# A change to a kernel

A Trainium2 kernel in Tile. Each change is traced through the code before it is run; then its result is given, and at the end why.

## The reference

~~~python
import jax, jax.numpy as jnp
from jax import lax
import numpy as np
D_MODEL = 1024
BATCH = 1
SEQ = 256
DEPTH = 2
MIX_WIDTH = D_MODEL
SGU_CHUNK = 128
SGU_WIDTH = MIX_WIDTH // 2
SGU_GROUPS = 4
SGU_GROUP_DIM = SGU_WIDTH // SGU_GROUPS
ATT_WIDTH = MIX_WIDTH - SGU_WIDTH
ATT_HEAD_DIM = 64
ATT_HEADS = ATT_WIDTH // ATT_HEAD_DIM
IDX_HEADS = 4
IDX_HEAD_DIM = 64
TOPK_MAX = 256
ROPE_THETA = 500000.0
ROPE_FRACTION = 4
D_FF = 2816
Q_BLOCK = 128
RMS_EPS = 1e-6
N_MOD = 9
OFF_SGU_U = 0
OFF_SGU_V = OFF_SGU_U + SGU_WIDTH
OFF_Q = OFF_SGU_V + SGU_WIDTH
OFF_K = OFF_Q + ATT_WIDTH
OFF_V = OFF_K + ATT_WIDTH
OFF_IQ = OFF_V + ATT_WIDTH
OFF_IK = OFF_IQ + IDX_HEADS * IDX_HEAD_DIM
OFF_IW = OFF_IK + IDX_HEAD_DIM
PROJ_WIDTH = OFF_IW + IDX_HEADS
kernel_name = "hymba_gmlp_dsa_macaron_adaln"
def rms_norm(x, g):
    xf = x.astype(jnp.float32)
    y = xf * lax.rsqrt(jnp.mean(xf * xf, axis=-1, keepdims=True) + RMS_EPS)
    return (y * g.astype(jnp.float32)).astype(x.dtype)
def modulate(h, shift, scale):
    return h * (1 + scale[:, None, :]) + shift[:, None, :]
def swiglu(h, w_in, w_out):
    g, u = jnp.split(h @ w_in, 2, axis=-1)
    return (jax.nn.silu(g) * u) @ w_out
def rope_tables(positions, rot_dim):
    inv_freq = ROPE_THETA ** (-jnp.arange(0, rot_dim, 2, dtype=jnp.float32) / rot_dim)
    ang = positions.astype(jnp.float32)[..., None] * inv_freq
    return jnp.cos(ang)[:, :, None, :], jnp.sin(ang)[:, :, None, :]
def partial_rope(x, cos, sin):
    half = cos.shape[-1]
    rot = 2 * half
    xr = x[..., :rot].astype(jnp.float32)
    x1, x2 = xr[..., :half], xr[..., half:]
    out = jnp.concatenate([x1 * cos - x2 * sin, x2 * cos + x1 * sin], axis=-1).astype(x.dtype)
    return jnp.concatenate([out, x[..., rot:]], axis=-1)
def chunked_sgu(u, v, w_s, b_s):
    B, S, _ = u.shape
    n_chunk = S // SGU_CHUNK
    v = v.reshape(B, n_chunk, SGU_CHUNK, SGU_GROUPS, SGU_GROUP_DIM)
    causal = jnp.tril(jnp.ones((SGU_CHUNK, SGU_CHUNK), dtype=bool))
    w = jnp.where(causal[None], w_s, 0).astype(v.dtype)
    mixed = jnp.einsum('gts,bnsgc->bntgc', w, v) + b_s.T[None, None, :, :, None].astype(v.dtype)
    return u * mixed.reshape(B, S, SGU_WIDTH)
def dsa_attention(q, k, v, qi, ki, wi):
    B, S = q.shape[0], q.shape[1]
    top_k = min(TOPK_MAX, S // 4)
    n_blk = S // Q_BLOCK
    def to_blocks(a):
        return a.reshape((B, n_blk, Q_BLOCK) + a.shape[2:]).swapaxes(0, 1)
    t_blocks = jnp.arange(S, dtype=jnp.int32).reshape(n_blk, Q_BLOCK)
    key_pos = jnp.arange(S, dtype=jnp.int32)
    ki_f = ki.astype(jnp.float32)
    scale = ATT_HEAD_DIM ** -0.5
    def one_block(args):
        qb, qib, wib, tb = args
        logits = jax.nn.relu(jnp.einsum('bqhd,bsd->bqhs', qib.astype(jnp.float32), ki_f))
        score = jnp.einsum('bqh,bqhs->bqs', wib.astype(jnp.float32), logits)
        causal = key_pos[None, :] <= tb[:, None]
        score = jnp.where(causal[None], score, -jnp.inf)
        _, idx = lax.top_k(score, top_k)
        valid = idx <= tb[None, :, None]
        kg = jax.vmap(lambda kb, ib: kb[ib])(k, idx)
        vg = jax.vmap(lambda vb, ib: vb[ib])(v, idx)
        s = jnp.einsum('bqhd,bqkhd->bhqk', qb, kg).astype(jnp.float32) * scale
        s = jnp.where(valid[:, None], s, -jnp.inf)
        p = jax.nn.softmax(s, axis=-1).astype(vg.dtype)
        return jnp.einsum('bhqk,bqkhd->bqhd', p, vg)
    out = lax.map(one_block, (to_blocks(q), to_blocks(qi), to_blocks(wi), t_blocks))
    return out.swapaxes(0, 1).reshape(B, S, ATT_WIDTH)
def token_mix(h, cos, sin, w_in, sgu_w, sgu_b, w_out):
    B, S, _ = h.shape
    p = h @ w_in
    u = jax.nn.gelu(p[..., OFF_SGU_U:OFF_SGU_V], approximate=False)
    va = jax.nn.gelu(p[..., OFF_SGU_V:OFF_Q], approximate=False)
    a_out = chunked_sgu(u, va, sgu_w, sgu_b)
    q = partial_rope(p[..., OFF_Q:OFF_K].reshape(B, S, ATT_HEADS, ATT_HEAD_DIM), cos, sin)
    k = partial_rope(p[..., OFF_K:OFF_V].reshape(B, S, ATT_HEADS, ATT_HEAD_DIM), cos, sin)
    v = p[..., OFF_V:OFF_IQ].reshape(B, S, ATT_HEADS, ATT_HEAD_DIM)
    qi = partial_rope(p[..., OFF_IQ:OFF_IK].reshape(B, S, IDX_HEADS, IDX_HEAD_DIM), cos, sin)
    ki = partial_rope(p[..., OFF_IK:OFF_IW][:, :, None, :], cos, sin)[:, :, 0, :]
    wi = p[..., OFF_IW:PROJ_WIDTH]
    b_out = dsa_attention(q, k, v, qi, ki, wi)
    return jnp.concatenate([a_out, b_out], axis=-1) @ w_out
def setup_inputs(seed: int = 0) -> dict:
    key = jax.random.key(seed)
    ks = jax.random.split(key, 24)
    f32 = jnp.float32
    L, D = DEPTH, D_MODEL
    def nrm(k, shape, scale):
        return jax.random.normal(k, shape, f32) * scale
    x = jax.random.normal(ks[0], (BATCH, SEQ, D), f32)
    c = jax.random.normal(ks[1], (BATCH, D), f32)
    positions = (jnp.arange(SEQ, dtype=jnp.int32)[None, :]
                 + jax.random.randint(ks[2], (BATCH, 1), 0, 4096, dtype=jnp.int32))
    return {
        "x": x,
        "c": c,
        "positions": positions,
        "ada_w": nrm(ks[3], (L, D, N_MOD * D), 0.5 * D ** -0.5),
        "ada_b": nrm(ks[4], (L, N_MOD * D), 0.01),
        "norm_ffn1": 1.0 + nrm(ks[5], (L, D), 0.02),
        "ffn1_w_in": nrm(ks[6], (L, D, 2 * D_FF), D ** -0.5),
        "ffn1_w_out": nrm(ks[7], (L, D_FF, D), D_FF ** -0.5),
        "norm_mix": 1.0 + nrm(ks[8], (L, D), 0.02),
        "mix_w_in": nrm(ks[9], (L, D, PROJ_WIDTH), D ** -0.5),
        "sgu_w": nrm(ks[10], (L, SGU_GROUPS, SGU_CHUNK, SGU_CHUNK), SGU_CHUNK ** -0.5),
        "sgu_b": 1.0 + nrm(ks[11], (L, SGU_GROUPS, SGU_CHUNK), 0.02),
        "mix_w_out": nrm(ks[12], (L, MIX_WIDTH, D), MIX_WIDTH ** -0.5),
        "norm_ffn2": 1.0 + nrm(ks[13], (L, D), 0.02),
        "ffn2_w_in": nrm(ks[14], (L, D, 2 * D_FF), D ** -0.5),
        "ffn2_w_out": nrm(ks[15], (L, D_FF, D), D_FF ** -0.5),
        "final_norm": 1.0 + nrm(ks[16], (D,), 0.02),
    }
def reference(x, c, positions, ada_w, ada_b, norm_ffn1, ffn1_w_in, ffn1_w_out,
              norm_mix, mix_w_in, sgu_w, sgu_b, mix_w_out,
              norm_ffn2, ffn2_w_in, ffn2_w_out, final_norm):
    cos, sin = rope_tables(positions, ATT_HEAD_DIM // ROPE_FRACTION)
    cos, sin = cos.astype(x.dtype), sin.astype(x.dtype)
    c_act = jax.nn.silu(c)
    for l in range(DEPTH):
        mod = c_act @ ada_w[l] + ada_b[l]
        sh1, sc1, g1, sh2, sc2, g2, sh3, sc3, g3 = jnp.split(mod, N_MOD, axis=-1)
        h = modulate(rms_norm(x, norm_ffn1[l]), sh1, sc1)
        x = x + 0.5 * g1[:, None, :] * swiglu(h, ffn1_w_in[l], ffn1_w_out[l])
        h = modulate(rms_norm(x, norm_mix[l]), sh2, sc2)
        x = x + g2[:, None, :] * token_mix(h, cos, sin, mix_w_in[l], sgu_w[l], sgu_b[l], mix_w_out[l])
        h = modulate(rms_norm(x, norm_ffn2[l]), sh3, sc3)
        x = x + 0.5 * g3[:, None, :] * swiglu(h, ffn2_w_in[l], ffn2_w_out[l])
    return rms_norm(x, final_norm)
_drawn_inputs = setup_inputs
def setup_inputs(seed=0):
    import zlib
    import numpy as np
    out = dict(_drawn_inputs(seed))
    spreads = {}
    factors = {'ada_b': 3.614,
     'norm_ffn1': 8.0,
     'norm_mix': 5.031,
     'sgu_b': 8.0,
     'norm_ffn2': 8.0,
     'final_norm': 2.866}
    for name, (base, spread) in spreads.items():
        noise = np.random.default_rng([zlib.crc32(name.encode()), seed]).standard_normal(out[name].shape)
        drawn = base * np.exp(spread * noise) if base else spread * noise
        out[name] = __import__('jax').numpy.asarray(drawn.astype(out[name].dtype))
    for name, factor in factors.items():
        out[name] = (out[name] * factor).astype(out[name].dtype)
    return out
~~~

## The kernel

This version passes the check below. Parts that the changes do not touch are left out, as marked.

~~~python
import math
from contextlib import ExitStack
import concourse.bass as bass
import concourse.tile as tile
from concourse import mybir
from concourse.masks import make_identity
from concourse._compat import with_exitstack
F32 = mybir.dt.float32
F32R = mybir.dt.float32r
I32 = mybir.dt.int32
AF = mybir.ActivationFunctionType
ALU = mybir.AluOpType
AX = mybir.AxisListType
P = 128
D = 1024
KD = D // P
DFF = 2816
KF = DFF // P
DEPTH = 2
EPS = 1e-6
NB = 11
LAG = 6
NRAW = 5
HOLD = 3
TAIL = 4
VX = 188
ADA_D = 4
D_EVP = 0
D_V = 0
D_V2 = 0
D_K = 0
D_Q = 0
D_SC = 12
TPA = 0
EV_D = 1
TR_D = 3
MA0 = 8
MA1 = 30
NG = 4
GW = D // NG
PEJ = 4
RED_ACT = 1
SCOL = 3
SPUMP = 0
FA0 = 20
FA1 = 66
NSRAW = 8
NV = 2
GAP = 0
# ... lines 50 to 54 left out
F0 = 14
F1 = 62
ADA0_ACT = 0
XN_ACT = 0
COL_D = 2
YH = 1
TRL = 5
XPOS = 2
WLEAD = 0
U_IT = 7
U_KT = 10
U_QT = 14
U_S = 16
U_PT = 21
U_PV = 25
U_SG = 18
U_SO = 21
U_TA = 23
U_EA = 23
U_V = 24
U_SC = 20
U_PE = 21
U_VA = 16
TKS = 2
U_KE = 9
U_QE = 12
PQ = 1
TOPK = 64
NEG = -3.0e38
TAKEN = -3.2e38
BIG = 1.0e30
INV_FREQ = [1.0, 0.1939227432012558, 0.03760603070259094, 0.007292664609849453,
# ... lines 87 to 89 left out
PI_IN = 3.1415925
@with_exitstack
def trunk(ctx, tc, x_in, c_in, pos_in, ada_w, ada_b, norm_ffn1, ffn1_w_in, ffn1_w_out,
# ... lines 93 to 95 left out
    V, S, G, T = nc.vector, nc.scalar, nc.gpsimd, nc.tensor
    ctx.enter_context(tc.manual_schedule())
    const = ctx.enter_context(tc.tile_pool(name="const", bufs=1))
    small = ctx.enter_context(tc.tile_pool(name="small", bufs=2))
    rawp = ctx.enter_context(tc.tile_pool(name="rawp", bufs=NRAW))
    hlp = ctx.enter_context(tc.tile_pool(name="hlp", bufs=NB))
    aap = ctx.enter_context(tc.tile_pool(name="aap", bufs=2))
    vecp = ctx.enter_context(tc.tile_pool(name="vecp", bufs=NV))
    accp = ctx.enter_context(tc.tile_pool(name="accp", bufs=6, space=bass.MemoryType.PSUM))
    tpp = ctx.enter_context(tc.tile_pool(name="tpp", bufs=2, space=bass.MemoryType.PSUM))
    def bcast_row(ap_row, n):
        return bass.AP(tensor=ap_row.tensor, offset=ap_row.offset, ap=[[0, P], [1, n]])
    ident = const.tile([P, P], F32, name="ident")
    make_identity(nc, ident)
    c_raw = const.tile([P, KD], F32, name="c_raw")
    nc.sync.dma_start(c_raw, c_in.rearrange("o (p j) -> (o p) j", p=P))
    ccol = const.tile([P, KD], F32, name="ccol")
    S.activation(ccol, c_raw, AF.Silu)
    negm = const.tile([P, 2 * P], F32, name="negm")
    V.memset(negm, 1.0)
    ones = const.tile([P, P], F32R, name="ones")
    V.tensor_copy(ones, negm[:, :P])
    mhalf = const.tile([P, 1], F32, name="mhalf")
    G.memset(mhalf, -0.5)
    def causal_mask():
        G.memset(negm, 0.0)
        G.affine_select(out=negm, in_=negm, pattern=[[-1, 2 * P]], compare_op=ALU.is_ge, fill=NEG,
                        base=P, channel_multiplier=1)
    posi = const.tile([P, 2], I32, name="posi")
    sbT = const.tile([P, DEPTH, 4], F32, name="sbT")
    cosT = const.tile([P, 2, 16], F32, name="cosT")
    sinT = const.tile([P, 2, 16], F32, name="sinT")
    def load_small():
        for b in range(2):
            G.dma_start(posi[:, b:b + 1], pos_in[:, b * P:(b + 1) * P].rearrange("o p -> p o"))
        for l in range(DEPTH):
            G.dma_start(sbT[:, l, :], sgu_b[l].rearrange("g t -> t g"))
    def rope_tables():
        posf = small.tile([P, 2], F32, name="posf", tag="posf")
        V.tensor_copy(posf, posi)
        yield
        invt = small.tile([P, 8], F32, name="invt", tag="invt")
# ... lines 138 to 140 left out
        ang = const.tile([P, 2, 8], F32, name="ang")
# ... lines 142 to 144 left out
        nf = const.tile([P, 2, 8], F32, name="nf")
        ni = const.tile([P, 2, 8], I32, name="ni")
        t2 = const.tile([P, 2, 8], F32, name="t2")
# ... lines 148 to 157 left out
        V.tensor_scalar(nf, ang, math.pi, None, op0=ALU.is_gt)
# ... lines 159 to 161 left out
        V.tensor_tensor(nf, nf, t2, op=ALU.subtract)
# ... lines 163 to 180 left out
    x = [const.tile([P, D], F32, name=f"x{b}") for b in range(2)]
    xm = [const.tile([P, D], F32, name=f"xm{b}") for b in range(2)]
    cols = const.tile([P, DEPTH, 96], F32, name="cols")
    ab = const.tile([P, DEPTH, 3, 2, KD], F32, name="ab")
# ... lines 185 to 188 left out
    def add_w(src, kt, cols):
        seq.append(dict(k="w", src=src, kt=kt, cols=cols))
        n_w[0] += 1
    def add_ada(l, v, kind, scale, gn):
        return [dict(k="a", l=l, v=v, j=j, kind=kind, scale=scale, gn=gn) for j in range(KD)]
    def ffn_units(w_in, w_out):
# ... lines 195 to 208 left out
    MIX_CHUNKS = [("idx", 2560 - VX, 324 + VX), ("k", 1536, 512), ("q", 1024, 512), ("va", 512, 512),
                  ("u", 0, 512), ("v", 2048, 512 - VX)]
    def mix_units(w_in, w_out):
        u = []
        for _, c0, w in MIX_CHUNKS:
            for k0 in range(0, KD, 2):
                u.append(dict(k="w", kt=2, cols=w,
                              src=w_in[k0 * P:(k0 + 2) * P, c0:c0 + w].rearrange(
                                  "(k p) c -> p k c", p=P)))
        for k in range(KD):
            u.append(dict(k="w", kt=1, cols=D, src=w_out[k * P:(k + 1) * P, :].rearrange(
                "(k p) c -> p k c", p=P)))
        return u
    def weave(us, ads, lo, hi):
        res, n = [], len(ads)
        tot = max(n // KD * (KD + GAP), 1)
        pos = [lo + (hi - lo) * (i // KD * (KD + GAP) + i % KD + GAP // 2) // tot for i in range(n)]
        ai = 0
        for i, e in enumerate(us):
            while ai < n and pos[ai] <= i:
                res.append(ads[ai])
                ai += 1
            res.append(e)
        res += ads[ai:]
        return res
    def vecs(l, names):
        r = []
        for nm in names:
            kind, i = nm[0], int(nm[1])
            gn = (norm_ffn1, norm_mix, norm_ffn2)[i - 1]
            v = (i - 1) * 3 + {"B": 0, "A": 1, "G": 2}[kind]
            r += add_ada(l, v, kind, 1.0 if i == 2 else 0.5, gn[l])
        return r
    phases = []
# ... lines 243 to 247 left out
        u3, _ = ffn_units(ffn2_w_in[l], ffn2_w_out[l])
# ... lines 249 to 267 left out
    hold = [0]
    W = []
# ... lines 270 to 273 left out
    vec = {}
    pend = []
    def defer(n, fn):
        pend.append([n, fn])
    def item_done():
        run = []
        for p_ in pend:
            p_[0] -= 1
        run = [p_ for p_ in pend if p_[0] <= 0]
        for p_ in run:
            pend.remove(p_)
        for p_ in run:
            p_[1]()
    def flush():
        while pend:
            pend.pop(0)[1]()
    def dma_fill():
        while dp[0] < len(seq):
# ... lines 292 to 300 left out
            if e["k"] == "s":
                t = startp[0].tile([P, D], F32, name="sraw", tag="sraw")
            else:
                t = rawp.tile([P, D], F32, name="raw", tag="raw")
# ... lines 305 to 320 left out
            else:
                l, v, j = e["l"], e["v"], e["j"]
                if j == KD - 1 and e["kind"] == "G":
                    e["vec"] = vecp.tile([P, D], F32, name="vec", tag="vec")
# ... lines 325 to 328 left out
    def ada_finish(e, hi, lo, slot):
        def run():
            t = e["vec"]
            for h in range(2):
                sl = slice(h * 512, h * 512 + 512)
                ps = tp_tile()
                T.matmul(ps, ones, hi[:, sl], start=True, stop=False)
                T.matmul(ps, ones, lo[:, sl], start=False, stop=True)
                V.tensor_tensor(t[:, sl], ps, t[:, sl], op=ALU.add)
            vec[(e["l"], e["kind"], e["v"] // 3 + 1)] = t
            ring[slot] = True
        return run
    have = set()
    def col_bias(l, i, kind, cs, k0):
        n = cs.shape[-1]
        v = (i - 1) * 3 + (kind == "A")
        bias = cols[:, l, v * KD + k0:v * KD + k0 + n]
        have.add((l, i, kind))
        if kind == "A":
            gn = cols[:, l, 72 + (i - 1) * KD + k0:72 + (i - 1) * KD + k0 + n]
            dst = ab[:, l, i - 1, 0, k0:k0 + n]
            V.scalar_tensor_tensor(dst, cs, 1.0, bias, op0=ALU.add, op1=ALU.add)
            V.tensor_tensor(dst, dst, gn, op=ALU.mult)
        else:
            V.tensor_tensor(ab[:, l, i - 1, 1, k0:k0 + n], cs, bias, op=ALU.add)
    def col_finish(e, acc):
        def run():
            cs = small.tile([P, KD], F32, name="cs", tag="cs")
            def half(h):
                ps = transposes(lambda i: acc[:, (h * 4 + i) * P:(h * 4 + i + 1) * P], 4)
                def red():
                    V.tensor_reduce(cs[:, h * 4:h * 4 + 4], ps.rearrange("p (k t) -> p k t", k=4),
                                    axis=AX.X, op=ALU.add)
                    if h == 1:
                        col_bias(e["l"], e["v"] // 3 + 1, e["kind"], cs, 0)
                evac_later(EV_D, red)
            half(0)
            defer(COL_D, lambda: half(1))
        return run
    def pump(quota=2, force=False):
        dma_fill()
        if hold[0] > 0 and not force:
            return
        while sp[0] < len(seq) and quota > 0:
            e = seq[sp[0]]
            if e["k"] == "s":
# ... lines 375 to 377 left out
                continue
            need = e["k"] == "w" or (e["kind"] == "G" and e["j"] == KD - 1)
            r = len(ring)
            if need and r >= NB and not ring[r - NB]:
                assert not force, (r, ring[r - NB:], wcur, [q[0] for q in pend])
                break
            if e["k"] == "a":
                j = e["j"]
                if j == 0:
                    aacc = accs[0] = aap.tile([P, D], F32, name="aacc", tag="aacc")
                    if ADA0_ACT:
                        S.activation(aacc, e["raw"], AF.Copy, scale=ccol[:, 0:1])
                    else:
                        V.tensor_scalar(aacc, e["raw"], ccol[:, 0:1], None, op0=ALU.mult)
                else:
                    aacc = accs[0]
                    V.scalar_tensor_tensor(aacc, e["raw"], ccol[:, j:j + 1], aacc,
                                           op0=ALU.mult, op1=ALU.add)
                if j == KD - 1 and e["kind"] != "G":
                    defer(ADA_D, col_finish(e, aacc))
            if need:
                ring.append(False)
                hi = hlp.tile([P, D], F32R, name="whi", tag="whi")
                lo = hlp.tile([P, D], F32R, name="wlo", tag="wlo")
                if e["k"] == "w":
                    n = e["kt"] * e["cols"]
                    src = e["raw"][:, :n]
                    quota -= 1
                else:
                    n = D
                    src = aacc
                S.activation(hi[:, :n], src, AF.Copy)
                V.tensor_tensor(lo[:, :n], src, hi[:, :n].bitcast(F32), op=ALU.subtract)
                if e["k"] == "w":
                    e["hi"], e["lo"], e["slot"] = hi, lo, r
                    W.append(e)
                else:
                    defer(ADA_D, ada_finish(e, hi, lo, r))
            sp[0] += 1
# ... lines 417 to 419 left out
    def next_w(b):
        while wcur[b] >= len(W):
            pump(1, force=True)
        e = W[wcur[b]]
        wcur[b] += 1
        kt, cols = e["kt"], e["cols"]
        n = kt * cols
        return (e["hi"][:, :n].rearrange("p (k c) -> p k c", k=kt),
                e["lo"][:, :n].rearrange("p (k c) -> p k c", k=kt), e["slot"])
    def release(b, w):
        if b == 1:
            ring[w[2]] = True
    def split_T(ps, hi, lo):
        S.activation(hi, ps, AF.Copy)
        V.tensor_tensor(lo, ps, hi.bitcast(F32), op=ALU.subtract)
    def mm3(ps, ahi, alo, whi, wlo, first, last):
        T.matmul(ps, ahi, whi, start=first, stop=False)
        T.matmul(ps, ahi, wlo, start=False, stop=False)
        T.matmul(ps, alo, whi, start=False, stop=last)
    rstd = {}
    HALF = [slice(0, 512), slice(512, 1024)]
    ssq = {}
    def square(b, h):
        if h == 0:
            ssq[b] = small.tile([P, 2], F32, name="ss", tag="ss")
        S.activation(xm[b][:, HALF[h]], x[b][:, HALF[h]], AF.Square, accum_out=ssq[b][:, h:h + 1])
    def finish_stats(b):
        ss = ssq[b]
        ms = small.tile([P, 1], F32, name="ms", tag="ms")
        V.tensor_tensor(ms, ss[:, 0:1], ss[:, 1:2], op=ALU.add)
        V.tensor_scalar(ms, ms, 1.0 / D, EPS, op0=ALU.mult, op1=ALU.add)
        r = small.tile([P, 1], F32, name="rstd", tag="rstd")
        G.tensor_tensor(r, ms, mhalf, op=ALU.pow)
        rstd[b] = r
    def norm_scale(b, h):
        if XN_ACT:
            S.activation(xm[b][:, HALF[h]], x[b][:, HALF[h]], AF.Copy, scale=rstd[b])
        else:
            V.tensor_scalar(xm[b][:, HALF[h]], x[b][:, HALF[h]], rstd[b], None, op0=ALU.mult)
    def new_hT(b):
        hT[b] = (const.tile([P, KD, P], F32R, name="hThi", tag=f"hThi{b}"),
                 const.tile([P, KD, P], F32R, name="hTlo", tag=f"hTlo{b}"))
    def norm_T(b, l, i, h):
        if h == 0:
            new_hT(b)
        assert (l, i, "A") in have and (l, i, "B") in have
        hi, lo = hT[b]
        ps = transposes(lambda q: xm[b][:, (h * 4 + q) * P:(h * 4 + q + 1) * P], 4)
        y = xm[b].rearrange("p (k t) -> p k t", k=KD)
        for q in range(4):
            k = h * 4 + q
            A, B = ab[:, l, i - 1, 0, k:k + 1], ab[:, l, i - 1, 1, k:k + 1]
            if h < YH:
                S.activation(y[:, k, :], ps[:, q * P:(q + 1) * P], AF.Identity, bias=B, scale=A)
            else:
                V.tensor_scalar(y[:, k, :], ps[:, q * P:(q + 1) * P], A, B, op0=ALU.mult, op1=ALU.add)
        def split():
            sl = slice(h * 4, h * 4 + 4)
            S.activation(hi[:, sl, :], y[:, sl, :], AF.Copy)
            V.tensor_tensor(lo[:, sl, :], y[:, sl, :], hi[:, sl, :].bitcast(F32), op=ALU.subtract)
        return split
    def update(b, l, i, acc, h):
        V.scalar_tensor_tensor(xm[b][:, HALF[h]], acc, 1.0 if i == 2 else 0.5, vec[(l, "G", i)][:, HALF[h]],
                               op0=ALU.mult, op1=ALU.mult)
        V.tensor_tensor(x[b][:, HALF[h]], x[b][:, HALF[h]], xm[b][:, HALF[h]], op=ALU.add)
    def final_scale(b, h):
        V.tensor_tensor(x[b][:, HALF[h]], x[b][:, HALF[h]], fin_g[0][:, HALF[h]], op=ALU.mult)
    def after_sub(b, pi):
        if pi + 1 < len(phases):
            _, l2, i2, _ = phases[pi + 1]
            finish_stats(b)
            hold[0] = HOLD
            def fin():
                for h in range(2):
                    norm_scale(b, h)
            def tr():
                for fn in [norm_T(b, l2, i2, h) for h in range(2)]:
                    fn()
            defer(1, fin)
            defer(TRL, tr)
        else:
            finish_stats(b)
            final_scale(b, 1)
            V.tensor_scalar(x[b][:, HALF[0]], x[b][:, HALF[0]], rstd[b], None, op0=ALU.mult)
            nc.sync.dma_start(out[0, b * P:(b + 1) * P, HALF[0]], x[b][:, HALF[0]])
            S.activation(x[b][:, HALF[1]], x[b][:, HALF[1]], AF.Copy, scale=rstd[b])
            S.dma_start(out[0, b * P:(b + 1) * P, HALF[1]], x[b][:, HALF[1]])
    def project(b, pi, n, operand, hook):
        _, l, i, _ = phases[pi]
        acc = [accp.tile([P, 512], F32, name="acc", tag="acc") for _ in range(2)]
        def half(k, w, h):
            ahi, alo = operand(k)
            mm3(acc[h], ahi, alo, w[0][:, 0, HALF[h]], w[1][:, 0, HALF[h]], k == 0, k == n - 1)
        for k in range(n - TAIL):
            w = next_w(b)
            release(b, w)
            for h in range(2):
                half(k, w, h)
            hook(k)
            yield
        ws = [next_w(b) for _ in range(TAIL)]
        for h in range(2):
            for q in range(0, TAIL, 2):
                for i_ in range(q, q + 2):
                    half(n - TAIL + i_, ws[i_], h)
                    if h == 1:
                        release(b, ws[i_])
                k = n - TAIL + h * TAIL // 2 + q // 2
                hook(k)
                if q + 2 == TAIL:
                    update(b, l, i, acc[h], h)
                    square(b, h)
                    if h == 0 and pi + 1 == len(phases):
                        final_scale(b, 0)
                    if h == 1:
                        after_sub(b, pi)
                    elif b == 1:
                        hold[0] = 1 << 20
                yield
    def ffn_gen(b, pi, env):
        hi, lo = hT[b]
        f = 0
        for c0, w in chunks:
            kt = 1024 // w
            acc = [accp.tile([P, 512], F32, name="acc", tag="acc") for _ in range(2)]
            for k0 in range(0, KD, kt):
                for s in range(2):
                    w_ = next_w(b)
                    wh, wl = w_[:2]
                    release(b, w_)
                    for kk in range(kt):
                        k = k0 + kk
                        mm3(acc[s][:, :w], hi[:, k, :], lo[:, k, :], wh[:, kk, :], wl[:, kk, :],
                            k == 0, k == KD - 1)
                    last = k0 + kt == KD and s == 1
                    if last:
                        def ev(acc=acc, f=f, w=w):
                            a = xm[b][:, 512:1024]
                            S.activation(a[:, :w], acc[0][:, :w], AF.Silu)
                            V.tensor_tensor(a[:, :w], a[:, :w], acc[1][:, :w], op=ALU.mult)
                            def tr(n=w // P):
                                aThi, aTlo = env["aThi"], env["aTlo"]
                                ps = transposes(lambda i: a[:, i * P:(i + 1) * P], n)
                                def ev2():
                                    split_T(ps[:, :n * P].rearrange("p (k t) -> p k t", k=n),
                                            aThi[:, f:f + n, b, :], aTlo[:, f:f + n, b, :])
                                evac_later(EV_D, ev2)
                            defer(TR_D, tr)
                        defer(EV_D, ev)
                    yield
            f += w // P
        aThi, aTlo = env["aThi"], env["aTlo"]
        yield from project(b, pi, KF, lambda k: (aThi[:, k, b, :], aTlo[:, k, b, :]), lambda k: None)
    def rope(t, nh, b, pool):
        v = t.rearrange("p (h d) -> p h d", d=64)
        xr = v[:, :, 0:16]
        t1 = pool.tile([P, 8, 16], F32, name="rt", tag="rt", bufs=1)
        V.tensor_tensor(t1[:, :nh, 0:8], v[:, :, 8:16],
                        sinT[:, b:b + 1, 0:8].to_broadcast([P, nh, 8]), op=ALU.mult)
        V.tensor_tensor(t1[:, :nh, 8:16], v[:, :, 0:8],
                        sinT[:, b:b + 1, 8:16].to_broadcast([P, nh, 8]), op=ALU.mult)
        V.tensor_tensor(xr, xr, cosT[:, b:b + 1, :].to_broadcast([P, nh, 16]), op=ALU.mult)
        V.tensor_tensor(xr, xr, t1[:, :nh], op=ALU.add)
    tp_n = [0]
    tp_ev = {}
    def tp_tile():
        m = tp_n[0]
        tp_n[0] += 1
        if m - 2 in tp_ev:
            tp_ev.pop(m - 2)()
        return tpp.tile([P, 512], F32, name="tp", tag="tp")
    def evac_later(n, fn, tiles=1):
        done = []
        def run():
            if not done:
                done.append(1)
                fn()
        for m in range(tp_n[0] - tiles, tp_n[0]):
            tp_ev[m] = run
        if n is not None:
            defer(n, run)
        return run
    def transposes(src, n):
        ps = tp_tile()
        for i in range(n):
            T.transpose(ps[:, i * P:(i + 1) * P], src(i), ident)
        return ps
    def sgu_prep(l, env):
        wr = xm[1][:, :512].rearrange("p (g s) -> p g s", g=4)
        G.dma_start(wr, sgu_w[l].rearrange("g t s -> t g s"))
        G.affine_select(out=wr, in_=wr, pattern=[[0, 4], [-1, P]], compare_op=ALU.is_ge, fill=0.0,
                        base=0, channel_multiplier=1)
        wT = const.tile([P, 4, P], F32, name="sguT", tag="sguT")
        def fin():
            ps = transposes(lambda i: wr[:, i, :], 4)
            S.activation(wT.rearrange("p g t -> p (g t)"), ps, AF.Copy)
        env["sgu_fin"] = fin
        env["sgu_T"] = wT
    def copy(dve, out, src):
        if dve:
            V.tensor_copy(out, src)
        else:
            S.activation(out, src, AF.Copy)
    def mix_gen(b, pi, env):
        _, l, _, _ = phases[pi]
# ... lines 625 to 631 left out
        def at(u, fn):
            hooks.setdefault(u, []).append(fn)
        st = {}
        def evac_idx():
            acc = st["acc_idx"]
            t = pool.tile([P, 512], F32, name="idx", tag="row", bufs=4)
            S.activation(t[:, 0:320], acc[:, VX:VX + 320], AF.Copy)
            S.activation(t[:, 384:388], acc[:, VX + 320:VX + 324], AF.Copy)
            copy(D_V2, vS[:, b, 512 - VX:512], acc[:, 0:VX])
            rope(t[:, 0:320], 5, b, pool)
            S.activation(t[:, 320:384], t[:, 256:320], AF.Copy)
            st["idx"] = t
        def tr_idx():
            t = st["idx"]
            st["tp_idx"] = transposes(lambda i: t[:, i * P:(i + 1) * P], 3)
        def ev_idx():
            ps = st["tp_idx"]
            qiT = pool.tile([P, 2, P], F32, name="qiT", tag="qiT", bufs=1)
            S.activation(qiT.rearrange("p a t -> p (a t)"), ps[:, 0:2 * P], AF.Copy)
            S.activation(kiT[:, b * P:(b + 1) * P], ps[:, 2 * P:3 * P], AF.Copy)
            st["qiT"] = qiT
        def logits():
            qiT = st["qiT"]
            st["lg"] = []
            for e in range(2):
                ps = accp.tile([P, 2, 2 * P], F32, name="acc", tag="acc")
                o = 64 * e
                for i in range(2):
                    T.matmul(ps[:, i, :nk], qiT[o:o + 64, i, :], kiT[o:o + 64, :nk],
                             start=True, stop=True)
                st["lg"].append(ps)
        def relu():
            rl = pool.tile([P, 4, 2 * P], F32, name="rl", tag="big")
            for e in range(2):
                S.activation(rl[:, e::2, :nk], st["lg"][e][:, :, :nk], AF.Relu)
            st["rl"] = rl
        def score():
            rl, t = st["rl"], st["idx"]
            sc = pool.tile([P, 2 * P], F32, name="score", tag="score")
            st["sc"] = sc[:, :nk]
            prev = negm[:, 2 * P - nk:]
            for h in range(4):
                V.scalar_tensor_tensor(sc[:, :nk], rl[:, h, :nk], t[:, 384 + h:385 + h], prev,
                                       op0=ALU.mult, op1=ALU.add)
                prev = sc[:, :nk]
        def topk(r0, r1):
            sc = st["sc"]
            for r in range(r0, r1):
                m8 = small.tile([P, 8], F32, name="m8", tag="m8")
                V.max(out=m8, in_=sc)
                V.match_replace(out=sc, in_to_replace=m8, in_values=sc, imm_value=TAKEN)
        def mask():
            sc = st["sc"]
            V.scalar_tensor_tensor(sc, sc, TAKEN, negm[:, 2 * P - nk:], op0=ALU.not_equal,
                                   op1=ALU.is_gt)
        def evac_qk(nm):
            t = pool.tile([P, 512], F32, name="row", tag="row", bufs=4)
            if nm == "q":
                S.activation(t, st["acc_q"], AF.Copy, scale=0.125)
            else:
                S.activation(t, st["acc_k"], AF.Copy)
            rope(t, 8, b, pool)
            st[nm] = t
        def tr_qk(nm):
            t = st[nm]
            st["tp_" + nm] = transposes(lambda i: t[:, i * P:(i + 1) * P], 4)
        def ev_k():
            copy(D_K, kT[:, :, b * P:(b + 1) * P], st["tp_k"].rearrange("p (a t) -> p a t", a=4))
        def ev_q():
            qT = pool.tile([P, 4, P], F32, name="qT", tag="qT", bufs=1)
            copy(D_Q, qT.rearrange("p a t -> p (a t)"), st["tp_q"])
            st["qT"] = qT
            st["nmx"] = small.tile([P, 8], F32, name="nmx", tag="nmx")
            st["sum"] = small.tile([P, 8], F32, name="sum", tag="sum")
        def s_mm(g):
            qT = st["qT"]
            st["S_ps", g] = []
            for e in range(2):
                ps = accp.tile([P, 2, 2 * P], F32, name="acc", tag="acc")
                o = 64 * e
                for i in range(2):
                    T.matmul(ps[:, i, :nk], qT[o:o + 64, g * 2 + i, :], kT[o:o + 64, g * 2 + i, :nk],
                             start=True, stop=True)
                st["S_ps", g].append(ps)
        def s_ev(g):
            sS = pool.tile([P, 4, 2 * P], F32, name="sS", tag="big")
            st["S", g] = sS
            for e in range(2):
                V.scalar_tensor_tensor(sS[:, e::2, :nk],
                                       st["sc"][:, None, :].to_broadcast([P, 2, nk]), -BIG,
                                       st["S_ps", g][e][:, :, :nk], op0=ALU.mult, op1=ALU.add)
            V.tensor_reduce(st["nmx"][:, g * 4:g * 4 + 4], sS[:, :, :nk], axis=AX.X, op=ALU.max,
                            negate=True)
        def soft(g):
            sS, nmx, sm = st["S", g], st["nmx"], st["sum"]
            for hh in range(4):
                h = g * 4 + hh
                S.activation(sS[:, hh, :nk], sS[:, hh, :nk], AF.Exp, bias=nmx[:, h:h + 1],
                             accum_out=sm[:, h:h + 1])
        def recip(g):
            sm = st["sum"]
            V.reciprocal(sm[:, g * 4:g * 4 + 4], sm[:, g * 4:g * 4 + 4])
        def scale_p(g):
            sS, sm = st["S", g], st["sum"]
            for hh in range(4):
                h = g * 4 + hh
                if not D_SC >> (2 * b + g) & 1:
                    S.activation(sS[:, hh, :nk], sS[:, hh, :nk], AF.Copy, scale=sm[:, h:h + 1])
                else:
                    V.tensor_scalar(sS[:, hh, :nk], sS[:, hh, :nk], sm[:, h:h + 1], None, op0=ALU.mult)
        def tr_p(g):
            sS = st["S", g]
            st["tp_P", g] = [transposes(lambda i: sS[:, i, s * P:(s + 1) * P], 4) for s in range(ns)]
        def ev_p(g):
            pt = pool.tile([P, 4, 2, P], F32, name="PT", tag="PT")
            st["PT", g] = pt
            for s in range(ns):
                copy(D_EVP >> (2 * b + g) & 1, pt[:, :, s, :],
                     st["tp_P", g][s].rearrange("p (a t) -> p a t", a=4))
        def evac_v():
            copy(D_V, vS[:, b, :512 - VX], st["acc_v"][:, :512 - VX])
        def pv(g):
            pt = st["PT", g]
            if g == 0:
                st["pv"] = accp.tile([P, 512], F32, name="acc", tag="acc")
            ps = st["pv"]
            for hh in range(4):
                h = g * 4 + hh
                o = 64 * (h % 2)
                for s in range(ns):
                    T.matmul(ps[o:o + 64, (h // 2) * P:(h // 2 + 1) * P],
                             vS[:, s, h * 64:(h + 1) * 64], pt[:, hh, s, :],
                             start=s == 0, stop=s == ns - 1)
        def evac_att():
            nhi, nlo = st["aout"]
            split_T(st["pv"].rearrange("p (k t) -> p k t", k=4), nhi[:, 4:8, :], nlo[:, 4:8, :])
        def evac_gelu(nm):
            t = pool.tile([P, 512], F32, name=nm, tag="row", bufs=4)
            S.activation(t, st["acc_" + nm], AF.Gelu)
            st[nm] = t
        def sgu_mm():
            va = st["va"]
            ps = accp.tile([P, 512], F32, name="acc", tag="acc")
            for g in range(4):
                T.matmul(ps[:, g * P:(g + 1) * P], wT[:, g, :], va[:, g * P:(g + 1) * P],
                         start=True, stop=True)
            st["mixed"] = ps
        def sgu_out():
            ps, u = st["mixed"], st["u"]
            for g in range(4):
                sl = slice(g * P, (g + 1) * P)
                V.scalar_tensor_tensor(u[:, sl], ps[:, sl], sbT[:, l, g:g + 1], u[:, sl],
                                       op0=ALU.add, op1=ALU.mult)
        def tr_a():
            u = st["u"]
            st["tp_a"] = transposes(lambda i: u[:, i * P:(i + 1) * P], 4)
        def ev_a():
            nhi = const.tile([P, KD, P], F32R, name="hThi", tag=f"hThi{b}")
            nlo = const.tile([P, KD, P], F32R, name="hTlo", tag=f"hTlo{b}")
            split_T(st["tp_a"].rearrange("p (k t) -> p k t", k=4), nhi[:, 0:4, :], nlo[:, 0:4, :])
            st["aout"] = (nhi, nlo)
        def at_tr(u, tr, ue, ev, tiles=1):
            run = []
            def tr_():
                tr()
                run.append(evac_later(None, ev, tiles))
            at(u, tr_)
            at(ue, lambda: run[0]())
# ... lines 800 to 827 left out
        for nm, c0, w in MIX_CHUNKS:
            acc = accp.tile([P, 512], F32, name="acc", tag="acc")
            for k0 in range(0, KD, 2):
# ... lines 831 to 841 left out
                yield
        def operand(j):
            ahi, alo = st["aout"]
            return ahi[:, j, :], alo[:, j, :]
        def hook(j):
            for fn in hooks.get(u_i + j, ()):
                fn()
# ... lines 849 to 852 left out
    def start_views(g):
        nj = D // GW
        for v in (1, 0):
            es = []
            for _ in range(KD // nj):
                while seq[spos[0]]["k"] != "s":
                    spos[0] += 1
                e = seq[spos[0]]
                spos[0] += 1
                e["done"] = True
                es += [e["view"][:, q, :] for q in range(nj)]
            su[(v, g)] = es
    def start_pe(g):
        for v in (1, 0):
            ps = su["dps"][v][:, (g % 2) * GW:(g % 2) * GW + GW]
            for j in range(PEJ):
                T.matmul(ps, su["diag"][:, j, :], su[(v, g)][j], start=j == 0, stop=j == PEJ - 1)
    def start_acc(g, vs=(1, 0)):
        prev, acc = {}, {}
        for v in vs:
            acc[v] = su[("acc", v, g)] = su["acc"][:, (2 * (g % 2) + v) * GW:(2 * (g % 2) + v + 1) * GW]
            prev[v] = su["dps"][v][:, (g % 2) * GW:(g % 2) * GW + GW]
        for j in range(PEJ, KD):
            for v in vs:
                V.scalar_tensor_tensor(acc[v], su[(v, g)][j], ccol[:, j:j + 1], prev[v],
                                       op0=ALU.mult, op1=ALU.add)
                prev[v] = acc[v]
        n_sd[0] += len(vs) * KD * GW // D
    def start_col(g):
        ps = su["cps"] = tp_tile()
        for v in (1, 0):
            for q in range(2):
                c = (1 - v) * 2 + q
                T.transpose(ps[:, c * P:(c + 1) * P], su[("acc", v, g)][:, q * P:(q + 1) * P], ident)
    def start_red(g):
        ps = su["cps"]
        cs = small.tile([P, KD], F32, name="cs", tag="cs")
        if RED_ACT:
            for c in range(4):
                S.activation(su["tmp"][:, 0, 0], ps[:, c * P:(c + 1) * P], AF.Copy, accum_out=cs[:, c:c + 1])
        else:
            V.tensor_reduce(cs[:, 0:4], ps.rearrange("p (k t) -> p k t", k=4), axis=AX.X, op=ALU.add)
        col_bias(0, 1, "A", cs[:, 0:2], 2 * g)
        col_bias(0, 1, "B", cs[:, 2:4], 2 * g)
    def start_hT(g, b):
        xh = su["xhT"]
        for k in (2 * g, 2 * g + 1):
            A, B = ab[:, 0, 0, 0, k:k + 1], ab[:, 0, 0, 1, k:k + 1]
            S.activation(hT[b][0][:, k, :], xh[:, k, b, :], AF.Identity, bias=B, scale=A)
            V.tensor_scalar(su["tmp"][:, k - 2 * g, b, :], xh[:, k, b, :], A, B, op0=ALU.mult, op1=ALU.add)
        V.tensor_tensor(hT[b][1][:, 2 * g:2 * g + 2, :], su["tmp"][:, :, b, :],
                        hT[b][0][:, 2 * g:2 * g + 2, :].bitcast(F32), op=ALU.subtract)
    def start_x(b):
        for h in range(2):
            norm_scale(b, h)
            ps = transposes(lambda q: xm[b][:, (h * 4 + q) * P:(h * 4 + q + 1) * P], 4)
            S.activation(su["xhT"][:, h * 4:h * 4 + 4, b, :], ps.rearrange("p (k t) -> p k t", k=4), AF.Copy)
    def load_cols(l):
        if l == 0:
            su["rows"] = startp[0].tile([P, DEPTH, P], F32, name="rows", tag="rows", bufs=1)
        r = su["rows"][:96, l, :]
        G.dma_start(r[:72, :], ada_b[l].rearrange("(r c) -> r c", c=P))
        for i, w in enumerate((norm_ffn1, norm_mix, norm_ffn2)):
            G.dma_start(r[72 + i * KD:72 + (i + 1) * KD, :], w[l].rearrange("(r c) -> r c", c=P))
    def col_T(l):
        ps = tp_tile()
        T.transpose(ps[:, :96], su["rows"][:96, l, :], ident[:96, :96])
        S.activation(cols[:, l, :], ps[:, :96], AF.Copy)
    rope_it = rope_tables()
    fin_g = [None]
    spos = [0]
    def start(item):
        n = 8 // NG
        load_cols(0)
        su["xhT"] = startp[0].tile([P, KD, 2, P], F32, name="xhT", tag="xhT", bufs=1)
        su["tmp"] = startp[0].tile([P, 2, 2, P], F32, name="stmp", tag="stmp", bufs=1)
        su["diag"] = startp[0].tile([P, PEJ, P], F32, name="diag", tag="diag", bufs=1)
        su["acc"] = aap.tile([P, D], F32, name="aacc", tag="aacc")
        su["dps"] = [accp.tile([P, 512], F32, name="acc", tag="acc") for _ in range(2)]
# ... lines 932 to 934 left out
        for j in range(PEJ):
            S.activation(su["diag"][:, j, :], ident, AF.Copy, scale=ccol[:, j:j + 1])
        hold[0] = 1 << 20
        start_views(0)
        start_pe(0)
        def stats(b):
            for h in range(2):
                square(b, h)
            finish_stats(b)
        start_acc(0, (1,))
        stats(0)
        start_x(0)
        col_T(0)
        if XPOS == 0:
            start_acc(0, (0,))
            stats(1)
            start_x(1)
        elif XPOS == 1:
            stats(1)
            start_acc(0, (0,))
            start_x(1)
        else:
            start_acc(0, (0,))
        load_cols(1)
        load_small()
        start_col(0)
        for g in range(NG):
# ... lines 962 to 967 left out
            start_hT(g, 0)
            if g == 0 and XPOS == 2:
                stats(1)
                start_x(1)
            start_hT(g, 1)
            if not last:
                start_acc(g + 1)
            else:
                hold[0] = 0
                pump(SPUMP)
            for q in range(2 * n):
                if q == SCOL and not last:
                    start_col(g + 1)
                item(q // n)
            if SCOL == 2 * n and not last:
                start_col(g + 1)
        col_T(1)
        hold[0] = 0
        causal_mask()
    gens = {}
    for pi, (kind, l, i, n) in enumerate(phases):
        with ExitStack() as es:
# ... lines 990 to 992 left out
            def item(b):
                if b not in gens:
                    gens[b] = (ffn_gen if kind == "f" else mix_gen)(b, pi, env)
                next(gens[b])
                cnt[b] += 1
                item_done()
                hold[0] -= 1
                if pi == 0 and cnt[0] > 10:
                    next(rope_it, None)
                pump(PQ)
            if pi == 0:
                with tc.tile_pool(name="startp", bufs=NSRAW) as sp_:
                    startp[0] = sp_
                    start(item)
            env["pool"] = es.enter_context(tc.tile_pool(name=f"ph{pi}", bufs=2))
            one = es.enter_context(tc.tile_pool(name=f"po{pi}", bufs=1))
            if kind == "f":
                env["aThi"] = one.tile([P, KF, 2, P], F32R, name="aThi")
                env["aTlo"] = one.tile([P, KF, 2, P], F32R, name="aTlo")
            else:
                env["kiT"] = one.tile([P, 2 * P], F32, name="kiT")
                env["kT"] = one.tile([P, 4, 2 * P], F32, name="kT")
                env["v"] = one.tile([P, 2, 512], F32, name="vS")
            while cnt[1] < n:
                if cnt[0] < n and cnt[0] - cnt[1] <= LAG:
# ... lines 1018 to 1022 left out
                    if pi == len(phases) - 1 and cnt[0] == n - 10:
                        fin_g[0] = vecp.tile([P, D], F32, name="vec", tag="vec")
# ... lines 1025 to 1027 left out
_INS = ['x', 'c', 'positions', 'ada_w', 'ada_b', 'norm_ffn1', 'ffn1_w_in', 'ffn1_w_out',
        'norm_mix', 'mix_w_in', 'sgu_w', 'sgu_b', 'mix_w_out', 'norm_ffn2', 'ffn2_w_in',
        'ffn2_w_out', 'final_norm']
_OUTS = [((1, 256, 1024), 'float32')]
def kernel(**inputs):
# ... lines 1033 to 1039 left out
    for name in _INS:
        a = _np.ascontiguousarray(inputs[name])
        arrays[f"in_{name}_dram"] = a
        args.append(nc.dram_tensor(f"in_{name}_dram", a.shape, _mybir.dt.from_np(a.dtype),
                                   kind="ExternalInput").ap())
    for i, (shape, dtype) in enumerate(_OUTS):
        dt = _mybir.dt.from_np(_np.dtype(dtype))
        args.append(nc.dram_tensor(f"out_{i}_dram", shape, dt, kind="ExternalOutput").ap())
# ... lines 1048 to 1052 left out
~~~

## The check

Each version is built for the chip and then run in the instruction-level simulator with its race detector on. The run must end, and the outputs must be finite and agree with the reference within bounds. A version can fail by a data race, a semaphore race, a deadlock, NaN or inf, wrong values, a read of memory that it has not written, or a refusal by the build. The simulator fills memory that was never written with NaN and refuses most reads of bytes that still belong to an earlier tile. Tile gives a tile its slot at its first write; tiles of one tag take their slots in the order in which the code first writes them, while other ready work may be reordered; a deadlock over slots is found when the kernel is built.

## Change 1, to the kernel above

~~~diff
--- before.py
+++ after.py
@@ -55,7 +55,6 @@
 F0 = 14
 F1 = 62
 ADA0_ACT = 0
-XN_ACT = 0
 COL_D = 2
 YH = 1
 TRL = 5
@@ -438,24 +437,25 @@
         T.matmul(ps, alo, whi, start=False, stop=last)
     rstd = {}
     HALF = [slice(0, 512), slice(512, 1024)]
+    PARTS = [slice(0, 512), slice(512, 768), slice(768, 1024)]
     ssq = {}
-    def square(b, h):
-        if h == 0:
-            ssq[b] = small.tile([P, 2], F32, name="ss", tag="ss")
-        S.activation(xm[b][:, HALF[h]], x[b][:, HALF[h]], AF.Square, accum_out=ssq[b][:, h:h + 1])
+    def square(b, sl, first):
+        if first:
+            ssq[b] = [small.tile([P, 4], F32, name="ss", tag="ss"), 0]
+        ss, c = ssq[b]
+        S.activation(xm[b][:, sl], x[b][:, sl], AF.Square, accum_out=ss[:, c:c + 1])
+        ssq[b][1] += 1
+        if ssq[b][1] == 3:
+            V.tensor_tensor(ss[:, 0:1], ss[:, 0:1], ss[:, 1:2], op=ALU.add)
     def finish_stats(b):
-        ss = ssq[b]
+        ss, n = ssq[b]
         ms = small.tile([P, 1], F32, name="ms", tag="ms")
-        V.tensor_tensor(ms, ss[:, 0:1], ss[:, 1:2], op=ALU.add)
-        V.tensor_scalar(ms, ms, 1.0 / D, EPS, op0=ALU.mult, op1=ALU.add)
+        V.tensor_scalar(ms, ss[:, 0:1], ss[:, n - 1:n], D * EPS, op0=ALU.add, op1=ALU.add)
         r = small.tile([P, 1], F32, name="rstd", tag="rstd")
         G.tensor_tensor(r, ms, mhalf, op=ALU.pow)
         rstd[b] = r
     def norm_scale(b, h):
-        if XN_ACT:
-            S.activation(xm[b][:, HALF[h]], x[b][:, HALF[h]], AF.Copy, scale=rstd[b])
-        else:
-            V.tensor_scalar(xm[b][:, HALF[h]], x[b][:, HALF[h]], rstd[b], None, op0=ALU.mult)
+        V.tensor_scalar(xm[b][:, HALF[h]], x[b][:, HALF[h]], rstd[b], D ** 0.5, op0=ALU.mult, op1=ALU.mult)
     def new_hT(b):
         hT[b] = (const.tile([P, KD, P], F32R, name="hThi", tag=f"hThi{b}"),
                  const.tile([P, KD, P], F32R, name="hTlo", tag=f"hTlo{b}"))
@@ -478,12 +478,12 @@
             S.activation(hi[:, sl, :], y[:, sl, :], AF.Copy)
             V.tensor_tensor(lo[:, sl, :], y[:, sl, :], hi[:, sl, :].bitcast(F32), op=ALU.subtract)
         return split
-    def update(b, l, i, acc, h):
-        V.scalar_tensor_tensor(xm[b][:, HALF[h]], acc, 1.0 if i == 2 else 0.5, vec[(l, "G", i)][:, HALF[h]],
+    def update(b, l, i, acc, sl):
+        V.scalar_tensor_tensor(xm[b][:, sl], acc, 1.0 if i == 2 else 0.5, vec[(l, "G", i)][:, sl],
                                op0=ALU.mult, op1=ALU.mult)
-        V.tensor_tensor(x[b][:, HALF[h]], x[b][:, HALF[h]], xm[b][:, HALF[h]], op=ALU.add)
-    def final_scale(b, h):
-        V.tensor_tensor(x[b][:, HALF[h]], x[b][:, HALF[h]], fin_g[0][:, HALF[h]], op=ALU.mult)
+        V.tensor_tensor(x[b][:, sl], x[b][:, sl], xm[b][:, sl], op=ALU.add)
+    def final_scale(b, sl):
+        V.scalar_tensor_tensor(x[b][:, sl], x[b][:, sl], D ** 0.5, fin_g[0][:, sl], op0=ALU.mult, op1=ALU.mult)
     def after_sub(b, pi):
         if pi + 1 < len(phases):
             _, l2, i2, _ = phases[pi + 1]
@@ -499,42 +499,47 @@
             defer(TRL, tr)
         else:
             finish_stats(b)
-            final_scale(b, 1)
+            final_scale(b, (HALF if b == 0 else PARTS)[-1])
             V.tensor_scalar(x[b][:, HALF[0]], x[b][:, HALF[0]], rstd[b], None, op0=ALU.mult)
             nc.sync.dma_start(out[0, b * P:(b + 1) * P, HALF[0]], x[b][:, HALF[0]])
             S.activation(x[b][:, HALF[1]], x[b][:, HALF[1]], AF.Copy, scale=rstd[b])
             S.dma_start(out[0, b * P:(b + 1) * P, HALF[1]], x[b][:, HALF[1]])
     def project(b, pi, n, operand, hook):
         _, l, i, _ = phases[pi]
-        acc = [accp.tile([P, 512], F32, name="acc", tag="acc") for _ in range(2)]
-        def half(k, w, h):
+        final = pi + 1 == len(phases)
+        parts = PARTS if final and b == 1 else HALF
+        acc = [accp.tile([P, 512], F32, name="acc", tag="acc")[:, :sl.stop - sl.start] for sl in parts]
+        def part(k, w, h):
             ahi, alo = operand(k)
-            mm3(acc[h], ahi, alo, w[0][:, 0, HALF[h]], w[1][:, 0, HALF[h]], k == 0, k == n - 1)
+            mm3(acc[h], ahi, alo, w[0][:, 0, parts[h]], w[1][:, 0, parts[h]], k == 0, k == n - 1)
         for k in range(n - TAIL):
             w = next_w(b)
             release(b, w)
-            for h in range(2):
-                half(k, w, h)
+            for h in range(len(parts)):
+                part(k, w, h)
             hook(k)
             yield
         ws = [next_w(b) for _ in range(TAIL)]
-        for h in range(2):
-            for q in range(0, TAIL, 2):
-                for i_ in range(q, q + 2):
-                    half(n - TAIL + i_, ws[i_], h)
-                    if h == 1:
-                        release(b, ws[i_])
-                k = n - TAIL + h * TAIL // 2 + q // 2
-                hook(k)
-                if q + 2 == TAIL:
-                    update(b, l, i, acc[h], h)
-                    square(b, h)
-                    if h == 0 and pi + 1 == len(phases):
-                        final_scale(b, 0)
-                    if h == 1:
-                        after_sub(b, pi)
-                    elif b == 1:
-                        hold[0] = 1 << 20
+        for h, sl in enumerate(parts):
+            for i_ in range(TAIL):
+                part(n - TAIL + i_, ws[i_], h)
+                if h + 1 == len(parts):
+                    release(b, ws[i_])
+                if i_ == 1:
+                    if h < 2:
+                        hook(n - TAIL + h * 2)
+                        yield
+            if h < 2:
+                hook(n - TAIL + h * 2 + 1)
+            update(b, l, i, acc[h], sl)
+            square(b, sl, h == 0)
+            if final and h + 1 < len(parts):
+                final_scale(b, sl)
+            if h + 1 == len(parts):
+                after_sub(b, pi)
+            elif b == 1:
+                hold[0] = 1 << 20
+            if h != 1 or len(parts) == 2:
                 yield
     def ffn_gen(b, pi, env):
         hi, lo = hT[b]
@@ -939,7 +944,7 @@
         start_pe(0)
         def stats(b):
             for h in range(2):
-                square(b, h)
+                square(b, HALF[h], h == 0)
             finish_stats(b)
         start_acc(0, (1,))
         stats(0)
~~~

### Trace

1. Hunks in order.
 - `XN_ACT` is deleted, along with its branch in `norm_scale`.
 - `PARTS` (512, 256, 256) is added. `ssq[b]` becomes a list `[tile, count]`, and tag `ss` grows from [P,2] to [P,4].
 - `finish_stats` forms sum + D*EPS in one `tensor_scalar`. `norm_scale` multiplies by `D ** 0.5`.
 - `update` and `final_scale` take a slice. `final_scale` also multiplies by `D ** 0.5`.
 - `after_sub` scales the last part.
 - `project` takes 2 or 3 `acc` tiles (PSUM, tag `acc`, bufs=6), and its tail loop and yields are rewritten.
 - `stats` passes `HALF[h], h == 0`.

2. Arithmetic of the statistics. With two parts, call 1 writes `ss[:, 0:1]` with c=0 and call 2 writes `ss[:, 1:2]` with c=1. The count is then 2, so `finish_stats` reads column 0 and `ss[:, n - 1:n]` = column 1. With three parts, columns 0, 1 and 2 are written. At count 3 `V.tensor_tensor(ss[:, 0:1], ss[:, 0:1], ss[:, 1:2])` folds column 1 in, then n=3 reads column 2. Every square is counted once. Column 3 is never read, so no unwritten bytes are touched. `ssq[b][1] += 1` mutates the list in place, and the local `c` was taken before it, so the column index is right.

3. Scale factors. r' = (sum + 1024*1e-6)^-0.5 = (1024*(mean+eps))^-0.5 = rstd/32. `norm_scale` gives x*r'*32, the former value. Are there other readers of `rstd[b]`? The printed ones are in `after_sub`, final branch: `V.tensor_scalar(... rstd[b] ...)` and `S.activation(... scale=rstd[b])`. There x must carry the factor 32, and `final_scale` supplies it if it reaches each column exactly once.

4. Coverage of `final_scale`. For b=0, `parts` is HALF: h=0 meets `final and h + 1 < len(parts)` and scales 0:512, then `after_sub` scales `HALF[-1]` = 512:1024. For b=1, h=0 scales 0:512, h=1 scales 512:768, h=2 goes to `after_sub`, which scales `PARTS[-1]` = 768:1024. Each column is scaled once. In each part `square` precedes `final_scale` in the code, so the square reads unscaled x. That write-after-read between ScalarE and VectorE on `x[b]` is tracked by Tile.

5. Operand legality. `V.tensor_scalar(ms, ss[:, 0:1], ss[:, n - 1:n], D * EPS, ...)` mixes a [P,1] pointer scalar with an immediate. The Trainium skill's VectorE page allows a scalar operand to be an fp32 immediate or a [P,1] operand. All operands are fp32 in SBUF from partition 0, so no quadrants differ. `norm_scale` has the same form. `final_scale` has two SBUF tensors and an immediate, both starting at partition 0.
 A same-engine read of column 0 after the VectorE fold is read-after-write. The skill says the DRAIN does not make that safe, so a semaphore is needed. Tile tracks it as a RAW dependency and emits the wait. No `tile_critical` surrounds it.

6. Yield count, two parts, TAIL=4.
 - h=0: matmuls 0,1, then `hook(n-4)`, yield; matmuls 2,3, then `hook(n-3)`, update, square, yield.
 - h=1: the same with `hook(n-2)` and `hook(n-1)`, `after_sub`, yield.
 This is four yields with the old hook indices and order. Releases occur at `h + 1 == len(parts)`, i.e. h=1, as before. `hold[0] = 1 << 20` for b=1 at h=0 is unchanged.

7. Yield count, three parts (b=1, last phase).
 - h=0: yields after i_=1 and at its end (`h != 1`): 2.
 - h=1: yields after i_=1; at the end h==1 and len is 3, so no yield: 3 total.
 - h=2: `if h < 2` suppresses the inner yield; the end yields: 4 total.
 With n-TAIL yields before, the generator still yields n items in all, so `next(gens[b])` neither raises StopIteration nor leaves `after_sub` unrun. Its fourth yield follows `after_sub`. Hooks get n-4..n-1, and are a no-op lambda in an ffn.

8. Matmul operands. Each part has its own bank. `acc[h]` is a [P,256] view for parts 1 and 2, and `w[0][:, 0, parts[h]]` has 256 columns, which match. Width 256 with F32R already appears: 2816 = 5*512+256 makes the last chunk 256 wide if chunks are 512, though `ffn_units` is partly unseen. The first matmul of a part has k==0 and start=True. A second group's start in the same bank would clear the first's bits, but each part owns a whole bank, so the interleaved groups do not meet. All three parts run k=0..17 in the main loop and 18..21 in the tail; stop falls at k=21.

9. PSUM slots: can 3 tiles fit in 6 beside the others? accp 6 banks + tpp 2 banks = 8, unchanged. When b=1's project first writes, b=0's project may hold 2. The last ffn chunk of b=1 holds 2 until `ev`. `defer(EV_D, ev)` with EV_D=1 is decremented to 0 in the same item's `item_done`, so its reads are issued before b=1's next item. They depend only on work written earlier, the matmuls among it. Remaining need: 2 + 3 = 5 of 6.
 Would strict rotation matter? The order b0 project (2), b1 last chunk (2), b1 project (3) makes the seventh tile land on b0's first accumulator, whose reader comes later on the PE queue: a cycle under fixed rotation. Slots come from a free pool at first write, though, so the chunk's freed banks serve it. That point closes.

10. Slot lifetimes elsewhere. Tag `ss` has 2 buffers for two b values, and each is read last in `finish_stats`, before its b allocates again. `fin_g[0]` is allocated at `cnt[0] == n - 10`, before b=0's `final_scale` at item n-3; its load lies in lines left out, but the time of that first use is not moved. For b=1 the uses come later still.

11. Does `xm[1]` clash? `a = xm[b][:, 512:1024]` is read by `tr` after TR_D=3 items, well before the update of 512:768 in the tail. `update` writes xm, reads it, then `square` overwrites it as scratch; this is per slice and tracked.

12. Names. `XN_ACT`, `half` inside `project`, and the old signatures have no printed users left. A hidden use cannot be excluded, but nothing printed points to one.

13. Weighing. No fault was found. The riskiest new access is the third `acc` tile of b=1 in the last phase. It is closed by `defer(EV_D, ev)` with EV_D=1, bufs=6 and the free-pool allocation. The forecast is that the version passes.

Verdict before the run: it passes the check (chance of passing: 90 in 100).

### Result

The version passed the check.

## Why change 1 passed

A near version produced NaN or inf:

~~~text
output 0 (1, 256, 1024): relative error nan (under 2e-2 is asked for); farthest at (0, 128, 0): nan for -2.305896282196045; 131072 of 262144 elements are not finite
~~~

From that version to this one:

~~~diff
--- before.py
+++ after.py
@@ -507,25 +507,21 @@
     def project(b, pi, n, operand, hook):
         _, l, i, _ = phases[pi]
-        acc = [accp.tile([P, 512], F32, name="acc", tag="acc") for _ in range(2)]
-        def half(k, w, h):
+        final = pi + 1 == len(phases)
+        parts = PARTS if final and b == 1 else HALF
+        acc = [accp.tile([P, 512], F32, name="acc", tag="acc")[:, :sl.stop - sl.start] for sl in parts]
+        def part(k, w, h):
             ahi, alo = operand(k)
-            mm3(acc[h], ahi, alo, w[0][:, 0, HALF[h]], w[1][:, 0, HALF[h]], k == 0, k == n - 1)
+            mm3(acc[h], ahi, alo, w[0][:, 0, parts[h]], w[1][:, 0, parts[h]], k == 0, k == n - 1)
         for k in range(n - TAIL):
             w = next_w(b)
             release(b, w)
-            for h in range(2):
-                half(k, w, h)
+            for h in range(len(parts)):
+                part(k, w, h)
             hook(k)
             yield
         ws = [next_w(b) for _ in range(TAIL)]
-        final = pi + 1 == len(phases)
-        parts = PARTS if final and b == 1 else HALF
         for h, sl in enumerate(parts):
-            a, o = acc[min(h, 1)], min(h, 1) * 512
             for i_ in range(TAIL):
-                k = n - TAIL + i_
-                ahi, alo = operand(k)
-                mm3(a[:, sl.start - o:sl.stop - o], ahi, alo, ws[i_][0][:, 0, sl], ws[i_][1][:, 0, sl],
-                    False, k == n - 1)
+                part(n - TAIL + i_, ws[i_], h)
                 if h + 1 == len(parts):
                     release(b, ws[i_])
@@ -536,5 +532,5 @@
             if h < 2:
                 hook(n - TAIL + h * 2 + 1)
-            update(b, l, i, a[:, sl.start - o:sl.stop - o], sl)
+            update(b, l, i, acc[h], sl)
             square(b, sl, h == 0)
             if final and h + 1 < len(parts):
@@ -544,5 +540,5 @@
             elif b == 1:
                 hold[0] = 1 << 20
-            if h < 2:
+            if h != 1 or len(parts) == 2:
                 yield
     def ffn_gen(b, pi, env):
~~~

The easiest break is the item count of `project` for `b == 1` in the last phase, where three parts must fit a tail of `TAIL` = 4 items. The driver calls `next(gens[b])` only `while cnt[1] < n`. Code after the n-th yield therefore never runs.

In this version the parts give 2, 1 and 1 yields. `if h != 1 or len(parts) == 2:` drops the yield between parts 1 and 2, so the third part and `after_sub(b, pi)` run before the last yield. The first 18 yields and these 4 make KF = 22.

The near version had `if h < 2:` there. Its parts gave 2, 2 and 0 yields. The fourth tail yield came before the third part, so its tail matmuls, its `update` and `after_sub(1, pi)` were never built. Both output DMAs for `b == 1` stand in `after_sub`.

The message fits: 131072 = 128 × 1024 elements not finite, farthest at (0, 128, 0), which is the whole of rows 128 to 255. These rows kept the NaN of unwritten memory. Columns 0 to 511 are lost too, although their sums were finished, because their output DMA stands in `after_sub` as well.

The rule comes from the code: a generator's work after its last requested yield is not emitted.

On a chip. No chip run of this version is shown, and a pass in the simulator leaves that open.

The trace in hindsight. The forecast was right. Step 7 decided it: it counted 2, 1 and 1 yields and noted that the fourth follows `after_sub`, which is exactly what the near version lacks.

Step 9 is false in "whose reader comes later on the PE queue": the accumulator's reader is `update`, a `V.scalar_tensor_tensor`; only the matmuls it depends on are on that queue. Its slot count, 2 + 3 = 5 of 6, stands.

Step 13 named the third `acc` tile as the riskiest access, while the yield placement was the more fragile point. The pass settles that the build finds slots for all three accumulators.

Steps 8, 10 and 12 leaned partly on left-out lines.

To carry over. When a change splits the tail of a generator that is driven for a fixed number of `next` calls, count the yields for every part count and check that the last store is emitted before the final requested yield.
